# Hybrid layer: recurrent unit, top-k sparse attention, paged decode, gated FFN

A Trainium2 kernel in raw Bass, and a series of changes to it. Each change is traced through the code, then its result is given.

The kernel runs one layer for 1024 prompt tokens and 8 decode tokens, kept feature-major as 8 blocks of 1032 columns. It normalizes and modulates the input, projects it, runs a recurrent branch and a top-256 selected attention branch with paged decode, mixes both through an output projection, and ends with a gated FFN of 11 passes. Large products split each operand into a high and a low float32r part, and weight units rotate through three slots of `wraw`, `wH` and `wL`. The five engines run separate instruction streams, and counting semaphores with drains order every shared buffer and PSUM bank. In the FFN loop `s_sg`, `s_af`, `s_dn` and `s_dne` each start at one, so a wait sits one above the plain count of finished steps.

## The inputs

The reference program's inputs, by name, type and shape:

~~~text
x_prompt: float32 [1, 1024, 1024]
x_sample: float32 [8, 1, 1024]
cache_k: float32 [1, 80, 128, 2, 64]
cache_v: float32 [1, 80, 128, 2, 64]
cache_ik: float32 [1, 80, 128, 64]
state_h: float32 [1, 8, 512]
state_conv: float32 [1, 8, 3, 512]
page_table: int32 [8, 8]
c_prompt: float32 [1, 1024]
c_sample: float32 [8, 1024]
ada_w: float32 [1, 1024, 6144]
ada_b: float32 [1, 6144]
ln1_g: float32 [1, 1024]
w_in: float32 [1, 1024, 2116]
conv_w: float32 [1, 4, 512]
conv_b: float32 [1, 512]
lru_wa: float32 [1, 8, 64, 64]
lru_ba: float32 [1, 512]
lru_wx: float32 [1, 8, 64, 64]
lru_bx: float32 [1, 512]
lru_lambda: float32 [1, 512]
q_norm_g: float32 [1, 64]
k_norm_g: float32 [1, 64]
gn_lru_g: float32 [1, 512]
gn_att_g: float32 [1, 512]
w_out: float32 [1, 1024, 1024]
ln2_g: float32 [1, 1024]
w_gate: float32 [1, 1024, 2816]
w_up: float32 [1, 1024, 2816]
w_down: float32 [1, 2816, 1024]
~~~

## The kernel

This version passes the check below. Parts that the changes do not touch are left out, as marked.

~~~python
from contextlib import ExitStack
import numpy as np
import concourse.bass as bass
from concourse import mybir
P = 128
ALU = mybir.AluOpType
ACT = mybir.ActivationFunctionType
AX = mybir.AxisListType
F32 = mybir.dt.float32
F32R = mybir.dt.float32r
BF16 = mybir.dt.bfloat16
I32 = mybir.dt.int32
D = 1024
KD = D // P
T = 1024
NB = 8
NTOK = T + NB
NCH = 3
CW = NTOK // NCH
TAIL = CW - NB
NTT = T // P
ALLT = NTT + 1
LRU = 512
LT = LRU // P
NH, NKV, HD = 8, 2, 64
GRP = NH // NKV
IH = 4
TOPK = 256
QK = NH * HD + NKV * HD
IQK = IH * HD + HD + IH
HALF = 8
PG = 8
NPOOL = 80
NKEY = PG * P + 1
DFF = 2816
FT = DFF // P
EPS = 1e-6
C_LRU = 8.0
SCALE = HD ** -0.5
NEG = -1.0e30
FIRST_SEL = TOPK // P
C_ID, C_CAUS, C_ONE, C_E4, C_E4T, C_M4, C_E8, C_E8T, C_ROPE = 0, 128, 256, 384, 416, 424, 428, 492, 500
C_ALL = C_ROPE + ALLT * 2 * HALF
V_LN1, V_LN2, V_CW, V_CB, V_BA, V_BX, V_LAM, V_GL, V_GA, V_ADA = 0, 8, 16, 32, 36, 40, 44, 48, 52, 56
V_ALL = 104
CHUNKS = [(1792, IQK), (1024, 384), (1408, 384)]
NU_LRU, NU_OUT = 8, 8
U_OUT = NU_LRU
U_FFN = NU_LRU + NU_OUT
FB = FT // 2
UPB = 6
SLOTS = 3
S_OFF = {}
# ... lines 54 to 57 left out
S_DEC = _o
S_ALL = _o + NKEY
SEL = [(i, P, P * (i + 1), S_OFF[i]) for i in range(FIRST_SEL, NTT)] + [(NTT, NB, NKEY, S_DEC)]
NSEL = len(SEL)
def halves(w):
    return [(a, min(512, w - a)) for a in range(0, w, 512)]
def build(nc, a, o):
    ctx = ExitStack()
    with ctx:
        def sb(name, shape, dt=F32):
            return ctx.enter_context(nc.sbuf_tensor(name, shape, dt))
        def sem(name):
            return ctx.enter_context(nc.semaphore(name))
# ... lines 71 to 102 left out
        RH, RP = base, base + 2 * KD * NTOK * 4
        size = 2 * KD * NTOK * 4 + 133504
        ctx.enter_context(nc.sbuf_tensor("arena", [P, size // 4], F32))
        def at(name, shape, off, dt=F32):
            return nc.alloc_sbuf_tensor_at(name, shape, dt, offset=off)
        A_X = RP + 100480
        hH = at("hH", [P, KD, NTOK], RH, F32R)
# ... lines 110 to 118 left out
        c_si = at("c_si", [1 + NB, D], RP + 90432)
        cT = at("cT", [P, KD, 1 + NB], RP + 94528)
        vrows = at("vrows", [V_ALL, P], RP + 94848)
        strows = at("strows", [P, P], RP + 95360)
# ... lines 123 to 128 left out
        cL = [at("cL0", [P, KD, 384], RP + 63904, F32R), at("cL1", [P, KD, 384], RP + 107776, F32R)]
        score = at("score", [P, S_ALL], RP + 39328)
        RING = RP + 60352
        wraw = [at(f"wraw{i}", [P, KD, P], RING + 4096 * i) for i in range(SLOTS)]
# ... lines 133 to 146 left out
        qsq = at("qsq", [P, ALLT, QK], Q5 + 8192)
        junk = at("junk", [P, S_ALL], RP + 27648, BF16)
        eqb = at("eqb", [P, NKEY], RP + 29760)
        preb = at("preb", [P, NKEY], RP + 33920)
# ... lines 151 to 158 left out
        lru_t = [at(f"lru{i}", [P, NTOK], RH + 43008 + 4160 * i) for i in range(4)]
        lrow = at("lrow", [80, P], RH + 59712)
        attT = at("attT", [P, ALLT, LT, P], RP)
        kpg = [at(f"kpg{i}", [P, PG, P], RH + 4096 * i) for i in range(2)]
# ... lines 163 to 182 left out
        ps = ctx.enter_context(nc.psum_tensor("ps", [P, 8, 512], F32))
        spill = nc.dram_tensor("x_feature_major", (P, KD, NTOK), F32).ap()
        def wide(b):
            return ps[:, b:b + 3, 0:CW]
        def cols(ap):
            return ap.rearrange("p (c n) -> p c n", c=NCH)
# ... lines 189 to 199 left out
        s_mt = sem("small_transposed")
        s_mte = sem("small_evacuated")
        s_exl = sem("exp_lambda")
        s_ikst = sem("index_keys_stored")
# ... lines 204 to 252 left out
        s_lt = sem("lasts_transposed")
        s_lte = sem("lasts_evacuated")
        s_kst = sem("k_stack")
        s_kt = sem("k_transposed")
# ... lines 257 to 300 left out
        s_l2 = sem("low2_ready")
        s_sg = sem("gate_silu")
        s_af = sem("ffn_product")
        s_aH = sem("ffn_high")
        s_aL = sem("ffn_low")
        s_dn = sem("down_product")
        s_dne = sem("down_added")
        s_yt = sem("y_transposed")
        s_yea = sem("y_evacuated")
        s_y = sem("y_final")
        s_yst = [sem(f"y_stored{i}") for i in range(2)]
        s_out = sem("outputs_stored")
        s_outs = sem("outputs_stored_pool")
        w_in = a["w_in"][0]
        gate_src = a["w_gate"][0].rearrange("(k p) n -> p k n", p=P)
        up_src = a["w_up"][0].rearrange("(k p) n -> p k n", p=P)
        out_src = a["w_out"][0].rearrange("(k p) n -> p k n", p=P)
        in_src = w_in.rearrange("(k p) n -> p k n", p=P)
        ada_src = a["ada_w"][0].rearrange("(k p) n -> p k n", p=P)
        N_OUT = [0]
        block = ctx.enter_context(nc.Block())
        @block.sync
        def _(sp):
# ... lines 324 to 347 left out
            for j, (c0, w) in enumerate(CHUNKS):
                if j == 0:
                    sp.wait_ge(s_modk, 12)
                    sp.wait_ge(s_mte, 3)
                if j == 2:
                    sp.wait_ge(s_cL, 1)
# ... lines 354 to 368 left out
            sp.wait_ge(s_pja, 19)
            sp.wait_ge(s_pjv, 13)
            sp.dma_start(o["v_prompt"][0, 0].rearrange("(t p) k d -> p t (k d)", p=P),
                         vt[:, 0:NTT, :]).then_inc(s_kvst, 16)
            sp.dma_start(o["v_sample"][0].rearrange("b t k d -> (b t) (k d)"), vt[0:NB, NTT, :]).then_inc(s_kvst, 16)
            sp.wait_ge(s_qkr, 1)
            sp.dma_start(o["k_prompt"][0, 0].rearrange("(t p) k d -> p t (k d)", p=P),
                         qk[:, 0:NTT, NH * HD:QK]).then_inc(s_kvst, 16)
            sp.dma_start(o["k_sample"][0].rearrange("b t k d -> (b t) (k d)"),
                         qk[0:NB, NTT, NH * HD:QK]).then_inc(s_kvst, 16)
            sp.dma_start(o["conv_sample"][0, :, 0:2, :], a["state_conv"][0, :, 1:3, :]).then_inc(s_out, 16)
            def load_unit(u, src, first=False):
                if u >= SLOTS:
                    sp.wait_ge(s_wL, u - SLOTS + 1)
                sp.dma_start(wraw[u % SLOTS][:], src).then_inc(s_wr[u % SLOTS], 16)
            sp.wait_ge(s_dsc, 1)
            sp.wait_ge(s_qkr, 1)
            for u in range(NU_LRU):
                c0 = (u // 2) * P + (u % 2) * LRU
                load_unit(u, in_src[:, :, c0:c0 + P])
            for n in range(6):
                load_unit(U_OUT + n, out_src[:, :, n * P:(n + 1) * P])
            sp.wait_ge(s_lte, 1)
            sp.dma_start(o["h_prompt"][0, 0].rearrange("(c f) -> c f", f=P), lrow[0:4, :]).then_inc(s_out, 16)
            sp.dma_start(o["h_sample"][0].rearrange("b (c f) -> (b c) f", f=P), lrow[4:36, :]).then_inc(s_out, 16)
            sp.dma_start(o["conv_prompt"][0, 0].rearrange("i (c f) -> (i c) f", f=P),
                         lrow[36:48, :]).then_inc(s_out, 16)
            sp.dma_start(o["conv_sample"][0, :, 2, :].rearrange("b (c f) -> b c f", f=P),
                         lrow[48:80, :]).then_inc(s_out, 16)
            sp.wait_ge(s_ote, NTT)
            for b in range(NB):
                if b >= 2:
                    sp.wait_ge(s_dkt, b - 1)
                for g in range(PG):
                    page = sp.value_load(pt_sb[0:1, b * PG + g:b * PG + g + 1], min_val=0, max_val=NPOOL - 1)
                    sp.dma_start(kpg[b % 2][:, g, :],
                                 a["cache_k"][0][bass.ds(page, 1)].rearrange("a s k d -> (a s) (k d)")
                                 ).then_inc(s_kpg[b % 2], 16)
            for b in range(NB):
                if b >= 2:
                    sp.wait_ge(s_dpu, b - 1)
                for g in range(PG):
                    page = sp.value_load(pt_sb[0:1, b * PG + g:b * PG + g + 1], min_val=0, max_val=NPOOL - 1)
                    sp.dma_start(vpg[b % 2][:, g, :],
                                 a["cache_v"][0][bass.ds(page, 1)].rearrange("a s k d -> (a s) (k d)")
                                 ).then_inc(s_vpg[b % 2], 16)
            for n in range(6, NU_OUT):
                load_unit(U_OUT + n, out_src[:, :, n * P:(n + 1) * P])
            sp.wait_ge(s_gL, 8)
            sp.wait_ge(s_spill, 16)
            sp.dma_start(xT[:], spill).then_inc(s_xback, 16)
            with sp.Fori(0, FB) as i:
                for k in range(UPB):
                    u = U_FFN + k
                    sp.wait_ge(s_wL, i * UPB + (u - SLOTS + 1))
                    if k < 4:
                        m = (gate_src, up_src)[k % 2]
                        src = m[:, :, bass.ds(i * (2 * P) + (k // 2) * P, P)]
                        sp.dma_start(wraw[u % SLOTS][:], src).then_inc(s_wr[u % SLOTS], 16)
                    else:
                        src = a["w_down"][0][bass.ds(i * (2 * P) + (k - 4) * P, P), :]
                        sp.dma_start(wraw[u % SLOTS][:].rearrange("p k n -> p (k n)"), src
                                     ).then_inc(s_wr[u % SLOTS], 16)
            for i in range(ALLT):
                sp.wait_ge(s_yea, 2 * i + 2)
                if i < NTT:
                    sp.dma_start(o["y_prompt"][0, i * P:(i + 1) * P, :], yo[i % 2][:]).then_inc(s_yst[i % 2], 16)
                else:
                    sp.dma_start(o["y_sample"].rearrange("b t d -> (b t) d"),
                                 yo[i % 2][0:NB, :]).then_inc(s_yst[i % 2], 16)
            sp.wait_ge(s_yst[0], 16 * 5)
            sp.wait_ge(s_yst[1], 16 * 4)
            sp.wait_ge(s_ikst, 16 * 2)
            sp.wait_ge(s_kvst, 16 * 4)
            sp.wait_ge(s_out, 16 * 5)
        @block.gpsimd
        def _(pool):
# ... lines 446 to 469 left out
        def _(act):
            A = nc.scalar.activation
# ... lines 472 to 479 left out
            act.wait_ge(s_xtv, 8)
            act.wait_ge(s_mte, 3)
            A(sp2[:, 0, :], sp2[:, 0, :], ACT.Exp, scale=-1.0).then_inc(s_exl, 1)
            for d in range(KD):
# ... lines 484 to 493 left out
            def chunk_high(j):
                w = CHUNKS[j][1]
                act.wait_ge(s_craw[j % 2], 16 * (j // 2 + 1))
                if j == 0:
                    act.wait_ge(s_l, KD + 1)
                if j == 1:
                    act.wait_ge(s_spill, 16)
                if j == 2:
                    act.wait_ge(s_pj, 9)
                nc.scalar.copy(cH[j % 2][:, :, 0:w], craw[j % 2][:, :, 0:w]).then_inc(s_cH, 1)
# ... lines 504 to 556 left out
            def high(u):
                s = u % SLOTS
                act.wait_ge(s_wr[s], 16 * (u // SLOTS + 1))
                if u >= SLOTS:
                    act.wait_ge(s_un, u - SLOTS + 1)
                nc.scalar.copy(wH[s][:], wraw[s][:]).then_inc(s_wH, 1)
            high(0)
            act.wait_ge(s_qkr, 1)
            for u in range(NU_LRU):
# ... lines 566 to 570 left out
                else:
                    A(cols(gel[:, c, :]), wide(3), ACT.Gelu_apprx_tanh).then_inc(s_lev, 1)
            high(U_OUT + 1)
            high(U_OUT + 2)
            for c in range(LT):
                xc, ga, gg, gt = lru_t
# ... lines 577 to 592 left out
            def q_high(i):
                act.wait_ge(s_kt, NTT) if i == 0 else act.wait_ge(s_qt, i)
                nc.scalar.copy(stk[:, :, 0, :].bitcast(F32R),
                               qk[:, i, 0:NH * HD].rearrange("p (h d) -> p h d", h=NH)).then_inc(s_qs, 1)
            def q_evac(i):
                act.wait_ge(s_qt, i + 1)
                if i >= 1:
                    act.wait_ge(s_lg, NH * i)
                nc.scalar.copy(qT[:], ps[:, 4:6, :].rearrange("p b (h t) -> p (b h) t", h=4)).then_inc(s_qte, 1)
# ... lines 602 to 618 left out
                s = b % 2
                nc.scalar.copy(kbT[s][:, 0:1024], ps[:, 4:6, :].rearrange("p b n -> p (b n)")).then_inc(s_dke, 1)
                if b == 0:
                    act.wait_ge(s_dqe, 2)
                nc.scalar.copy(kbT[s][:, 1024:1025], knew[:, b:b + 1]).then_inc(s_dke, 1)
            act.wait_ge(s_dmx, 1)
            A(dlg[:], dlg[:], ACT.Exp, bias=dsm[:, 1:2], scale=SCALE, accum_out=dsm[:, 2:3]).then_inc(s_dex, 1)
            for n in range(8):
                if n >= 2:
                    act.wait_ge(s_gsu, n - 1)
                c = n % 4
                if n < 4:
                    if n == 0:
                        act.wait_ge(s_dat, 4)
                    A(nsq[n % 2][:], gel[:, c, :], ACT.Square).then_inc(s_gsq, 2)
                else:
                    A(nsq[n % 2][:, 0:T].rearrange("p (t n) -> p t n", t=NTT), attT[:, 0:NTT, c, :],
                      ACT.Square).then_inc(s_gsq, 1)
                    A(nsq[n % 2][:, T:NTOK], attT[:, NTT, c, 0:NB], ACT.Square).then_inc(s_gsq, 1)
            act.wait_ge(s_gv, 2)
            A(nr[0][:], nr[0][:], ACT.Sqrt).then_inc(s_gr, 1)
            A(nr[1][:], nr[1][:], ACT.Sqrt).then_inc(s_gr, 1)
            act.wait_ge(s_out, 16 * 5)
            for n in range(8):
                act.wait_ge(s_gt, n + 1)
                nc.scalar.copy(mixH[:, n, :], nt[:]).then_inc(s_gH, 1)
            for u in range(U_OUT + 3, U_FFN):
                high(u)
            for d in range(KD):
                if d == 0:
                    act.wait_ge(s_res, KD + 1)
                if d >= 2:
                    act.wait_ge(s_su2, d - 1)
                A(nsq[d % 2][:], xT[:, d, :], ACT.Square).then_inc(s_sq2, 1)
            act.wait_ge(s_v2, 1)
            A(nr[0][:], nr[0][:], ACT.Sqrt).then_inc(s_r2, 1)
            for d in range(KD):
                act.wait_ge(s_t2, d + 1)
                A(h2H[:, d, 0:T], nt[:, 0:T], ACT.Identity, bias=mod[:, 24 + d, 0:1]).then_inc(s_h2, 1)
            act.wait_ge(s_t2, KD + 1)
            nc.scalar.copy(h2H[:, :, T:NTOK], samp[:]).then_inc(s_h2, 1)
            act.drain().then_inc(s_sg, 1)
            with act.Fori(0, FB) as i:
                def high_ffn(k):
                    u = U_FFN + k
                    s = u % SLOTS
                    act.wait_ge(s_wr[s], i * 32 + 16 * (u // SLOTS + 1))
                    act.wait_ge(s_un, i * UPB + (u - SLOTS + 1))
                    nc.scalar.copy(wH[s][:], wraw[s][:]).then_inc(s_wH, 1)
                high_ffn(0)
                high_ffn(1)
                for f in range(2):
                    act.wait_ge(s_un, i * UPB + (U_FFN + 2 * f + 1))
                    act.wait_ge(s_af, i * 2 + (f + 1))
                    A(cols(sg[:]), wide(0), ACT.Silu).then_inc(s_sg, 1)
                    high_ffn(2 + 2 * f)
                    high_ffn(3 + 2 * f)
                    act.wait_ge(s_af, i * 2 + (f + 2))
                    if f == 0:
                        act.wait_ge(s_dn, i * 24 + 1)
                    nc.scalar.copy(aH[:, f, :], af[:]).then_inc(s_aH, 1)
            for i in range(ALLT):
                m = P if i < NTT else NB
                act.wait_ge(s_yt, 2 * i + 1)
                if i >= 2:
                    act.wait_ge(s_yst[i % 2], 16 * (i // 2))
                nc.scalar.copy(yo[i % 2][0:m, 0:512], ps[0:m, 2 * (i % 2), :]).then_inc(s_yea, 1)
                act.wait_ge(s_yt, 2 * i + 2)
                nc.scalar.copy(yo[i % 2][0:m, 512:D], ps[0:m, 2 * (i % 2) + 1, :]).then_inc(s_yea, 1)
        @block.vector
        def _(dve):
            V = nc.vector
            def stt(out, in0, scalar, in1, op0, op1):
                return V.scalar_tensor_tensor(out=out, in0=in0, scalar=scalar, in1=in1, op0=op0, op1=op1)
            for g in range(1, 16, 2):
                dve.wait_ge(s_tr, g + 1)
                i, hf = g // 2, g % 2
                V.tensor_copy(xT[:, 4 * hf:4 * hf + 4, i * P:(i + 1) * P],
                              ps[:, g % 4, :].rearrange("p (k t) -> p k t", k=4)).then_inc(s_xtv, 1)
            dve.wait_ge(s_mt, 1)
            V.tensor_copy(xT[:, :, T:NTOK], ps[:, 4, 0:64].rearrange("p (k b) -> p k b", k=KD)).then_inc(s_mte, 1)
            dve.wait_ge(s_mt, 2)
            V.tensor_copy(cT[:], ps[:, 7, 0:72].rearrange("p (k b) -> p k b", k=KD)).then_inc(s_mte, 1)
            dve.wait_ge(s_mt, 3)
            V.tensor_copy(vec[:], ps[:, 5, 0:V_ALL])
            V.tensor_copy(stT[:], ps[:, 5, 128:256])
            V.tensor_copy(gqk[:], ps[:, 5, 256:384].rearrange("p (g d) -> p g d", g=2))
            dve.drain()
            lam = vec[:, V_LAM:V_LAM + LT]
            stt(sp2[:, 0, :], lam, -1.0, lam, ALU.mult, ALU.max).then_inc(s_mte, 1)
            dve.wait_ge(s_modk, 12)
            V.tensor_tensor(mod[:], ps[:, 6, 0:432].rearrange("p (g b) -> p g b", b=1 + NB),
                            vec[:, V_ADA:V_ADA + 48].unsqueeze(2).to_broadcast([P, 48, 1 + NB]), ALU.add)
            dve.drain()
            def gains(row, scale_at):
                V.tensor_scalar(g1p[:], mod[:, scale_at:scale_at + KD, :], 1.0, None, ALU.add)
                dve.drain()
                V.tensor_tensor(g1p[:], g1p[:], vec[:, row:row + KD].unsqueeze(2).to_broadcast([P, KD, 1 + NB]),
                                ALU.mult)
                dve.drain()
            gains(V_LN1, 8)
            dve.wait_ge(s_squ, KD)
            def variance(dst, banks, n):
                V.tensor_scalar(cols(dst), wide(banks), 1.0 / n, EPS, ALU.mult, ALU.add)
            variance(rb[:], 0, D)
            dve.drain().then_inc(s_var, 1)
            dve.wait_ge(s_rt, 1)
            def modulated(rr, t, high_t, low_t, shift_at, s_t, s_h, s_l):
                V.reciprocal(rr[:], rr[:])
                dve.drain()
                for d in range(KD):
                    stt(t[:, 0:T], xT[:, d, 0:T], g1p[:, d, 0:1], rr[:, 0:T], ALU.mult, ALU.mult).then_inc(s_t, 1)
                    dve.wait_ge(s_h, d + 1)
                    stt(low_t[:, d, 0:T], t[:, 0:T], mod[:, shift_at + d, 0:1], high_t[:, d, 0:T].bitcast(F32),
                        ALU.add, ALU.subtract).then_inc(s_l, 1)
                    dve.drain()
                V.tensor_tensor(samp[:], xT[:, :, T:NTOK], g1p[:, :, 1:], ALU.mult)
                dve.drain()
                V.tensor_tensor(samp[:], samp[:], rr[:, T:NTOK].unsqueeze(1).to_broadcast([P, KD, NB]), ALU.mult)
                dve.drain()
                V.tensor_tensor(samp[:], samp[:], mod[:, shift_at:shift_at + KD, 1:], ALU.add).then_inc(s_t, 1)
                dve.wait_ge(s_h, KD + 1)
                V.tensor_tensor(low_t[:, :, T:NTOK], samp[:], high_t[:, :, T:NTOK].bitcast(F32),
                                ALU.subtract).then_inc(s_l, 1)
# ... lines 743 to 784 left out
            for i in range(NTT):
# ... lines 786 to 793 left out
                if i >= FIRST_SEL:
                    w = P * (i + 1)
                    sc = score[:, S_OFF[i]:S_OFF[i] + w]
                    for h in range(IH):
                        g = IH * (i - FIRST_SEL) + h
# ... lines 799 to 822 left out
            dve.wait_ge(s_dsc, 1)
            V.tensor_copy(score[0:NB, S_DEC:S_DEC + 1024], ps[0:NB, 4:6, :].rearrange("p b n -> p (b n)"))
            V.tensor_copy(score[0:NB, S_DEC + 1024:S_DEC + 1025], ps[0:NB, 6, 0:1])
            dve.wait_ge(s_qsq, 1)
            V.tensor_reduce(rstd[:], qsq[:].rearrange("p t (h d) -> p t h d", h=NH + NKV), AX.X, ALU.add)
            dve.drain()
            V.tensor_scalar(rstd[:], rstd[:], 1.0 / HD, EPS, ALU.mult, ALU.add).then_inc(s_qv, 1)
            dve.wait_ge(s_qr, 1)
            V.reciprocal(rstd[:], rstd[:])
            dve.drain()
            for i in range(ALLT):
                v = qk[:, i, :].rearrange("p (h d) -> p h d", h=NH + NKV)
                V.tensor_tensor(v, v, rstd[:, i, :].unsqueeze(2).to_broadcast([P, NH + NKV, HD]), ALU.mult)
            dve.drain()
            for i in range(ALLT):
                v = qk[:, i, :].rearrange("p (h d) -> p h d", h=NH + NKV)
                for g, (h0, h1) in enumerate(((0, NH), (NH, NH + NKV))):
                    V.tensor_tensor(v[:, h0:h1, :], v[:, h0:h1, :],
                                    gqk[:, g, :].unsqueeze(1).to_broadcast([P, h1 - h0, HD]), ALU.mult)
            dve.drain()
            rotate(qk, 0, NH + NKV)
            V.memset(keyK[:], 0)
            V.memset(keyX[:], 0)
            V.memset(keyC[:], -2147483648)
            V.memset(bit[:], 0x40000000)
            dve.drain().then_inc(s_qkr, 1)
            def count(op, thr):
                for n, (i, m, w, off) in enumerate(SEL):
                    V.tensor_scalar(junk[0:m, off:off + w], score[0:m, off:off + w], thr[0:m, n:n + 1].bitcast(F32), 0.0,
                                    op, ALU.add, accum_out=cnt[0:m, n:n + 1])
                dve.drain()
            def take():
                V.tensor_scalar(keep[:], cnt[:], float(TOPK), None, ALU.is_ge)
                dve.drain()
                V.copy_predicated(keyK[:], keep[:], keyC[:])
                dve.drain()
            dve.wait_ge(s_ikst, 32)
            count(ALU.is_ge, keyX)
            take()
            V.tensor_scalar(keyM[:], keyK[:], 31, None, ALU.arith_shift_right)
            dve.drain()
            V.tensor_scalar(keyM[:], keyM[:], -1, -2147483648, ALU.bitwise_xor, ALU.bitwise_or)
            dve.drain()
            with dve.Fori(0, 31) as _i:
                V.tensor_scalar(keyC[:], keyK[:], bit[:, 0:1], None, ALU.bitwise_or)
                stt(keyX[:], keyK[:], bit[:, 0:1], keyM[:], ALU.bitwise_or, ALU.bitwise_xor)
                dve.drain()
                V.tensor_scalar(bit[:], bit[:], 1, None, ALU.logical_shift_right)
                count(ALU.is_ge, keyX)
                take()
            V.tensor_tensor(keyX[:], keyK[:], keyM[:], ALU.bitwise_xor)
# ... lines 874 to 876 left out
            dve.drain()
            for n, (i, m, w, off) in enumerate(SEL):
                thr = keyX[0:m, n:n + 1].bitcast(F32)
                sc = score[0:m, off:off + w]
                e, p = eqb[0:m, 0:w], preb[0:m, 0:w]
                V.tensor_scalar(e, sc, thr, None, ALU.is_equal)
                dve.drain()
                V.tensor_tensor_scan(p, e, e, 0.0, ALU.add, ALU.max)
                dve.drain()
                stt(e, p, cnt[0:m, n:n + 1], e, ALU.is_le, ALU.mult)
                dve.drain()
                stt(p, sc, thr, e, ALU.is_gt, ALU.add)
                dve.drain()
                V.tensor_scalar(sc, p, 1.0, -NEG, ALU.subtract, ALU.mult)
# ... lines 891 to 954 left out
            dve.wait_ge(s_lt, 1)
            V.tensor_copy(lrow[:], ps[0:80, 3, 0:P]).then_inc(s_lte, 1)
            kst = stk[:].rearrange("p h r d -> p (h r d)").rearrange("p (s k r c d) -> p s k r c d", s=2, k=NKV, r=2, c=2)
            for i in range(NTT):
# ... lines 959 to 969 left out
            def probs_evac(g):
                i = g // NH
                dve.wait_ge(s_ptt, g + 1)
                if g >= 2:
                    dve.wait_ge(s_pv, g - 1)
                V.tensor_copy(pT[g % 2][:, 0:i + 1, :],
                              ps[:, 4:6, :].rearrange("p b (k t) -> p (b k) t", k=4)[:, 0:i + 1, :]
                              ).then_inc(s_pte, 1)
            def heads(i):
                dve.wait_ge(s_ex, NH * (i + 1))
                V.reciprocal(rinv[:], rsum[:])
                dve.wait_ge(s_pv, NH * (i + 1))
                dve.drain()
                V.tensor_tensor(ob[:].rearrange("p (h d) -> p h d", h=NH),
                                ps[:, 6 + i % 2, :].rearrange("p (h d) -> p h d", h=NH),
                                rinv[:].unsqueeze(2).to_broadcast([P, NH, HD]), ALU.mult).then_inc(s_ob, 1)
            for i in range(NTT):
# ... lines 987 to 991 left out
                for h in range(NH):
# ... lines 993 to 998 left out
                    if i >= FIRST_SEL:
                        V.tensor_tensor(lg[s][:, 0:w], src[:, 0:w], score[:, S_OFF[i]:S_OFF[i] + w], ALU.add)
                    else:
                        if w > P:
# ... lines 1003 to 1070 left out
            for n in range(KD):
                dve.wait_ge(s_un, U_OUT + n + 1)
                b0 = 3 * (n % 2)
                g1 = mod[:, 16 + n, 0:1]
                x3 = cols(xT[:, n, :])
                stt(x3[:, 0:2, :], ps[:, b0:b0 + 2, 0:CW], g1, x3[:, 0:2, :], ALU.mult, ALU.add)
                stt(x3[:, 2, 0:TAIL], ps[:, b0 + 2, 0:TAIL], g1, x3[:, 2, 0:TAIL], ALU.mult, ALU.add)
                V.tensor_copy(samp[:, n, :], ps[:, b0 + 2, TAIL:CW])
                dve.drain().then_inc(s_res, 1)
            def sample_residual(gate_at, src):
                V.tensor_tensor(src[:], src[:], mod[:, gate_at:gate_at + KD, 1:], ALU.mult)
                dve.drain()
                V.tensor_tensor(xT[:, :, T:NTOK], xT[:, :, T:NTOK], src[:], ALU.add)
                dve.drain()
            sample_residual(16, samp)
            dve.drain().then_inc(s_res, 1)
            dve.wait_ge(s_su2, KD)
            variance(nr[0][:], 0, D)
            dve.drain()
            V.memset(samp2[:], 0.0).then_inc(s_v2, 1)
            dve.wait_ge(s_r2, 1)
            modulated(nr[0], nt, h2H, h2L, 24, s_t2, s_h2, s_l2)
            dve.drain()
            dve.drain().then_inc(s_af, 1)
            dve.drain().then_inc(s_dne, 1)
            with dve.Fori(0, FB) as i:
                for f in range(2):
                    dve.wait_ge(s_sg, i * 2 + (f + 2))
                    dve.wait_ge(s_un, i * UPB + (U_FFN + 2 * f + 2))
                    V.tensor_tensor(cols(af[:]), wide(3), cols(sg[:]), ALU.mult).then_inc(s_af, 1)
                    dve.wait_ge(s_aH, i * 2 + (f + 1))
                    V.tensor_tensor(aL[:, f, :], af[:], aH[:, f, :].bitcast(F32), ALU.subtract).then_inc(s_aL, 1)
                    dve.drain()
                for n in range(KD):
                    for c in range(NCH):
                        q = n * NCH + c
                        w = CW if c < 2 else TAIL
                        dve.wait_ge(s_dn, i * 24 + (q + 2))
                        xp = xT[:, n, c * CW:c * CW + w]
                        ins = stt(xp, ps[:, 6 + q % 2, 0:w], mod[:, 40 + n, 0:1], xp, ALU.mult, ALU.add)
                        if c == 2:
                            ins = V.tensor_tensor(samp2[:, n, :], samp2[:, n, :], ps[:, 6 + q % 2, TAIL:CW], ALU.add)
                            dve.drain().then_inc(s_dne, 1)
                        else:
                            ins.then_inc(s_dne, 1)
                dve.drain()
            sample_residual(40, samp2)
            dve.drain().then_inc(s_y, 1)
        @block.tensor
        def _(pe):
            mm, tr = pe.matmul, pe.transpose
            pe.wait_ge(s_const, 16)
            for i in range(NTT):
                pe.wait_ge(s_x[i], 16)
                for hf in range(2):
                    g = 2 * i + hf
                    if g >= 4:
                        pe.wait_ge((s_xta, s_xtv)[g % 2], (g - 4) // 2 + 1)
                    for k in range(4):
                        ins = tr(ps[:, g % 4, k * P:(k + 1) * P], xin[:, i, (4 * hf + k) * P:(4 * hf + k + 1) * P],
# ... lines 1131 to 1142 left out
            mm(ps[:, 5, 256:384], ones[0:1, :], grow[0:1, :], start=True, stop=True).then_inc(s_mt, 1)
            pe.wait_ge(s_mte, 2)
            for j in range(12):
                pe.wait_ge(s_ada[j % 4], 16 * (j // 4 + 1))
                for q in range(4):
                    g = 4 * j + q
                    for k in range(KD):
                        ins = mm(ps[:, 6, g * 9:g * 9 + 9], ada[j % 4][:, k, q * P:(q + 1) * P], cT[:, k, :],
                                 start=(k == 0), stop=(k == KD - 1))
                ins.then_inc(s_modk, 1)
            def stats(src, ready, used, b0, n, first=0, per=1):
                for d in range(n):
                    pe.wait_ge(ready, per * (first + d + 1))
                    for c in range(NCH):
                        ins = mm(ps[:, b0 + c, 0:CW], ones, src[(first + d) % 2][:, c * CW:(c + 1) * CW],
                                 start=(d == 0), stop=(d == n - 1))
                    ins.then_inc(used, 1)
# ... lines 1160 to 1217 left out
            def decode_index(b):
                pe.wait_ge(s_die, 2 * (b + 1))
                if b == 0:
                    pe.wait_ge(s_diw, 2)
                for c, (n0, n) in enumerate(halves(NKEY)):
                    ins = mm(ps[0:32, c, 0:n], iqb[:].rearrange("p b k -> p (b k)")[:, 32 * b:32 * b + 32],
                             ikb[b % 2][:, n0:n0 + n], start=(b == 0), stop=(b == NB - 1))
                return ins
# ... lines 1226 to 1240 left out
            def unit(u, hi, lo, b0):
                s = u % SLOTS
                for k in range(KD):
                    for c in range(NCH):
                        cc = slice(c * CW, (c + 1) * CW)
                        dst = ps[:, b0 + c, 0:CW]
                        mm(dst, wH[s][:, k, :], hi[:, k, cc], start=(k == 0), stop=False)
                        mm(dst, wH[s][:, k, :], lo[:, k, cc], start=False, stop=False)
                        ins = mm(dst, wL[s][:, k, :], hi[:, k, cc], start=False, stop=(k == KD - 1))
                ins.then_inc(s_un, 1)
# ... lines 1251 to 1279 left out
            pe.wait_ge(s_kte, NTT)
            pe.wait_ge(s_lte, 1)
            def logits(g):
                i, h = g // NH, g % NH
# ... lines 1284 to 1299 left out
            def transposed(g):
                i = g // NH
                pe.wait_ge(s_ex, g + 1)
                if g >= 1:
                    pe.wait_ge(s_pte, g)
                for k in range(i + 1):
                    ins = tr(ps[:, 4 + k // 4, (k % 4) * P:(k % 4 + 1) * P], lg[g % 2][:, k * P:(k + 1) * P], ident)
                ins.then_inc(s_ptt, 1)
            def mixed(g):
                i, h = g // NH, g % NH
                kv = h // GRP
                pe.wait_ge(s_pte, g + 1)
                if h == 0 and i >= 2:
                    pe.wait_ge(s_ote, i - 1)
                for k in range(i + 1):
                    ins = mm(ps[:, 6 + i % 2, h * HD:(h + 1) * HD], pT[g % 2][:, k, :],
                             vt[:, k, kv * HD:(kv + 1) * HD], start=(k == 0), stop=(k == i))
                ins.then_inc(s_pv, 1)
# ... lines 1318 to 1334 left out
            for c, (n0, n) in enumerate(halves(NKEY)):
                ins = mm(ps[0:64, c, 0:n], consts[0:NB, C_E8:C_E8 + 64], score[0:NB, S_DEC + n0:S_DEC + n0 + n],
                         start=True, stop=False)
            ins.then_inc(s_dlg, 1)
            def decode_logits(b):
                pe.wait_ge(s_dke, 2 * (b + 1))
                for c, (n0, n) in enumerate(halves(NKEY)):
                    ins = mm(ps[0:64, c, 0:n], qb[:].rearrange("p b k -> p (b k)")[:, 64 * b:64 * b + 64],
                             kbT[b % 2][:, n0:n0 + n], start=False, stop=(b == NB - 1))
                ins.then_inc(s_dlg, 1)
# ... lines 1345 to 1356 left out
            for g in range(PG):
                tr(ps[:, 3, g * 64:(g + 1) * 64], dlg[:, g * P:(g + 1) * P], ident[0:64, 0:64])
            mm(ps[0:NB, 4, 0:64], consts[0:64, C_E8T:C_E8T + NB], ddg[:], start=True, stop=True).then_inc(s_dpt, 1)
            pe.wait_ge(s_dpe, 1)
            mm(ps[:, 5, 0:64], vt[0:NB, NTT, :], ptl[:], start=True, stop=False, skip_group_check=True)
            for b in range(NB):
                pe.wait_ge(s_vpg[b % 2], 16 * PG * (b // 2 + 1))
                for g in range(PG):
                    ins = mm(ps[:, 5, 8 * b:8 * b + 8], vpg[b % 2][:, g, :], dpT[:, g, 8 * b:8 * b + 8],
                             start=False, stop=(g == PG - 1), skip_group_check=True)
                ins.then_inc(s_dpu, 1)
            stats(nsq, s_gsq, s_gsu, 0, 4, first=0, per=2)
            stats(nsq, s_gsq, s_gsu, 3, 4, first=4, per=2)
            pe.wait_ge(s_gL, 8)
            for n in range(NU_OUT):
                u = U_OUT + n
                pe.wait_ge(s_wL, u + 1)
                if n >= 2:
                    pe.wait_ge(s_res, n - 1)
                unit(u, mixH, mixL, 3 * (n % 2))
            stats(nsq, s_sq2, s_su2, 0, KD)
            pe.wait_ge(s_l2, KD + 1)
            pe.sem_inc(s_dn, 1)
            with pe.Fori(0, FB) as i:
                for k in range(4):
                    u = U_FFN + k
                    pe.wait_ge(s_wL, i * UPB + (u + 1))
                    if k % 2 == 0:
                        pe.wait_ge(s_sg, i * 2 + (k // 2 + 1))
                    else:
                        pe.wait_ge(s_af, i * 2 + (k // 2 + 1))
                    unit(u, h2H, h2L, 3 * (k % 2))
                pe.wait_ge(s_wL, i * UPB + (U_FFN + 6))
                pe.wait_ge(s_aL, i * 2 + 2)
                for n in range(KD):
                    for c in range(NCH):
                        q = n * NCH + c
                        if q >= 2:
                            pe.wait_ge(s_dne, i * 24 + q)
                        else:
                            pe.wait_ge(s_dne, i * 24 + 1)
                        dst = ps[:, 6 + q % 2, 0:CW]
                        cc = slice(c * CW, (c + 1) * CW)
                        for f in range(2):
                            s = (U_FFN + 4 + f) % SLOTS
                            mm(dst, wH[s][:, n, :], aH[:, f, cc], start=(f == 0), stop=False)
                            mm(dst, wH[s][:, n, :], aL[:, f, cc], start=False, stop=False)
                            ins = mm(dst, wL[s][:, n, :], aH[:, f, cc], start=False, stop=(f == 1))
                        ins.then_inc(s_dn, 1)
                pe.wait_ge(s_dn, i * 24 + 25)
                for f in range(2):
                    pe.sem_inc(s_un, 1)
            pe.wait_ge(s_y, 1)
            for i in range(ALLT):
                m = P if i < NTT else NB
                for hf in range(2):
                    if i >= 2:
                        pe.wait_ge(s_yea, 2 * (i - 2) + hf + 1)
                    for k in range(4):
                        ins = tr(ps[0:m, 2 * (i % 2) + hf, k * P:(k + 1) * P], xT[:, 4 * hf + k, i * P:i * P + m],
                                 ident)
                    ins.then_inc(s_yt, 1)
_INS = ['x_prompt', 'x_sample', 'cache_k', 'cache_v', 'cache_ik', 'state_h', 'state_conv', 'page_table',
        'c_prompt', 'c_sample', 'ada_w', 'ada_b', 'ln1_g', 'w_in', 'conv_w', 'conv_b', 'lru_wa', 'lru_ba',
        'lru_wx', 'lru_bx', 'lru_lambda', 'q_norm_g', 'k_norm_g', 'gn_lru_g', 'gn_att_g', 'w_out', 'ln2_g',
        'w_gate', 'w_up', 'w_down']
_OUTS = [('y_prompt', (1, T, D)), ('y_sample', (NB, 1, D)),
         ('k_prompt', (1, 1, T, NKV, HD)), ('v_prompt', (1, 1, T, NKV, HD)), ('ik_prompt', (1, 1, T, HD)),
         ('h_prompt', (1, 1, LRU)), ('conv_prompt', (1, 1, 3, LRU)),
         ('k_sample', (1, NB, 1, NKV, HD)), ('v_sample', (1, NB, 1, NKV, HD)), ('ik_sample', (1, NB, 1, HD)),
         ('h_sample', (1, NB, LRU)), ('conv_sample', (1, NB, 3, LRU))]
def table():
    c = np.zeros((P, C_ALL), np.float32)
# ... lines 1430 to 1435 left out
    c[0:32, C_M4:C_M4 + 4] = np.tile(np.eye(4), (8, 1))
# ... lines 1437 to 1445 left out
def kernel(**inputs):
# ... lines 1447 to 1452 left out
    for name in _INS:
        x = _np.ascontiguousarray(inputs[name])
        arrays["in_" + name] = x
        ins[name] = nc.dram_tensor("in_" + name, x.shape, _mybir.dt.from_np(x.dtype), kind="ExternalInput").ap()
    x = table()
    arrays["in_consts"] = x
    ins["consts"] = nc.dram_tensor("in_consts", x.shape, _mybir.dt.from_np(x.dtype), kind="ExternalInput").ap()
    for name, shape in _OUTS:
        outs[name] = nc.dram_tensor("out_" + name, shape, _mybir.dt.float32, kind="ExternalOutput").ap()
# ... lines 1462 to 1465 left out
~~~

## The check

Each version is built for the chip and then run in the instruction-level simulator with its race detector on. The run must end, and the outputs must be finite and agree with the reference within bounds. A version can fail by a data race (a PSUM bank conflict among them), a semaphore race, a deadlock, NaN or inf, wrong values, a read of memory that it has not written, or a refusal by the build. The simulator fills memory that was never written with NaN and refuses most reads of bytes that still belong to an earlier tile.

## Change 1, to the kernel above

~~~diff
--- before.py
+++ after.py
@@ -657,7 +657,6 @@
                 A(h2H[:, d, 0:T], nt[:, 0:T], ACT.Identity, bias=mod[:, 24 + d, 0:1]).then_inc(s_h2, 1)
             act.wait_ge(s_t2, KD + 1)
             nc.scalar.copy(h2H[:, :, T:NTOK], samp[:]).then_inc(s_h2, 1)
-            act.drain().then_inc(s_sg, 1)
             with act.Fori(0, FB) as i:
                 def high_ffn(k):
                     u = U_FFN + k
@@ -669,13 +668,13 @@
                 high_ffn(1)
                 for f in range(2):
                     act.wait_ge(s_un, i * UPB + (U_FFN + 2 * f + 1))
-                    act.wait_ge(s_af, i * 2 + (f + 1))
+                    act.wait_ge(s_af, i * 2 + f)
                     A(cols(sg[:]), wide(0), ACT.Silu).then_inc(s_sg, 1)
                     high_ffn(2 + 2 * f)
                     high_ffn(3 + 2 * f)
-                    act.wait_ge(s_af, i * 2 + (f + 2))
+                    act.wait_ge(s_af, i * 2 + (f + 1))
                     if f == 0:
-                        act.wait_ge(s_dn, i * 24 + 1)
+                        act.wait_ge(s_dn, i * 24)
                     nc.scalar.copy(aH[:, f, :], af[:]).then_inc(s_aH, 1)
             for i in range(ALLT):
                 m = P if i < NTT else NB
@@ -1091,21 +1090,18 @@
             dve.wait_ge(s_r2, 1)
             modulated(nr[0], nt, h2H, h2L, 24, s_t2, s_h2, s_l2)
             dve.drain()
-            dve.drain().then_inc(s_af, 1)
-            dve.drain().then_inc(s_dne, 1)
             with dve.Fori(0, FB) as i:
                 for f in range(2):
-                    dve.wait_ge(s_sg, i * 2 + (f + 2))
+                    dve.wait_ge(s_sg, i * 2 + (f + 1))
                     dve.wait_ge(s_un, i * UPB + (U_FFN + 2 * f + 2))
                     V.tensor_tensor(cols(af[:]), wide(3), cols(sg[:]), ALU.mult).then_inc(s_af, 1)
                     dve.wait_ge(s_aH, i * 2 + (f + 1))
                     V.tensor_tensor(aL[:, f, :], af[:], aH[:, f, :].bitcast(F32), ALU.subtract).then_inc(s_aL, 1)
-                    dve.drain()
                 for n in range(KD):
                     for c in range(NCH):
                         q = n * NCH + c
                         w = CW if c < 2 else TAIL
-                        dve.wait_ge(s_dn, i * 24 + (q + 2))
+                        dve.wait_ge(s_dn, i * 24 + (q + 1))
                         xp = xT[:, n, c * CW:c * CW + w]
                         ins = stt(xp, ps[:, 6 + q % 2, 0:w], mod[:, 40 + n, 0:1], xp, ALU.mult, ALU.add)
                         if c == 2:
@@ -1376,15 +1372,14 @@
                 unit(u, mixH, mixL, 3 * (n % 2))
             stats(nsq, s_sq2, s_su2, 0, KD)
             pe.wait_ge(s_l2, KD + 1)
-            pe.sem_inc(s_dn, 1)
             with pe.Fori(0, FB) as i:
                 for k in range(4):
                     u = U_FFN + k
                     pe.wait_ge(s_wL, i * UPB + (u + 1))
                     if k % 2 == 0:
-                        pe.wait_ge(s_sg, i * 2 + (k // 2 + 1))
+                        pe.wait_ge(s_sg, i * 2 + k // 2)
                     else:
-                        pe.wait_ge(s_af, i * 2 + (k // 2 + 1))
+                        pe.wait_ge(s_af, i * 2 + k // 2)
                     unit(u, h2H, h2L, 3 * (k % 2))
                 pe.wait_ge(s_wL, i * UPB + (U_FFN + 6))
                 pe.wait_ge(s_aL, i * 2 + 2)
@@ -1392,9 +1387,9 @@
                     for c in range(NCH):
                         q = n * NCH + c
                         if q >= 2:
-                            pe.wait_ge(s_dne, i * 24 + q)
+                            pe.wait_ge(s_dne, i * 24 + (q - 1))
                         else:
-                            pe.wait_ge(s_dne, i * 24 + 1)
+                            pe.wait_ge(s_dne, i * 24)
                         dst = ps[:, 6 + q % 2, 0:CW]
                         cc = slice(c * CW, (c + 1) * CW)
                         for f in range(2):
@@ -1403,7 +1398,7 @@
                             mm(dst, wH[s][:, n, :], aL[:, f, cc], start=False, stop=False)
                             ins = mm(dst, wL[s][:, n, :], aH[:, f, cc], start=False, stop=(f == 1))
                         ins.then_inc(s_dn, 1)
-                pe.wait_ge(s_dn, i * 24 + 25)
+                pe.wait_ge(s_dn, i * 24 + 24)
                 for f in range(2):
                     pe.sem_inc(s_un, 1)
             pe.wait_ge(s_y, 1)
~~~

The change removes the starting increments of `s_sg`, `s_af`, `s_dne` and `s_dn`, lowers the waits on them in the FFN loop by one, and drops the `dve.drain()` after the `aL` subtraction. Two things are to be checked: whether every lowered wait still names the increment its data depends on, and whether the `aL` read of `af` is ordered before the next write of `af`.

`s_sg` and `s_af` rise twice per pass, `s_dn` and `s_dne` 24 times (8 × 3). With no starting increments, the product for `f` waits for `s_sg` at `i * 2 + (f + 1)`, the count of its own `Silu`. The `aH` copy waits for its own product. The `s_dn` wait at `i * 24 + (q + 1)` is group `q` itself, and `s_dne` at `i * 24 + (q - 1)` covers group `q - 2`, the previous user of that bank. Every lowered wait names the right increment.

`af` is one buffer. The vector engine queues the `f = 0` subtraction, which reads `af[:]`, and then the `f = 1` product, which writes `cols(af[:])`. Between them stand two waits: `s_sg`, raised by the second `Silu`, and `s_un`, raised by the fourth unit. Neither depends on the subtraction. Its own increment, `s_aL`, is awaited in the printed lines only by the tensor engine, ahead of the down products. The Trainium skill's VectorE page says the flush between two vector instructions is no data fence, so the write of `af` is unordered against that read.

Verdict: it fails with a data race.

Result: the version failed with a data race.

~~~text
RaceCondition: Single-core race (core 0)
WRITE(af_148) without proper synchronization with prior op READ(af_148) which is DVE instruction #1133, but this WRITE is only synchronized with DVE instructions through #1132.
Prior Instruction I-5477 : DVE TensorTensor wait:S[ffn_high]>=R[DVE_tmp_5467] out=[dt.float32r@aL_146_set:[[2064, 128], [1, 1032]]] in=[dt.float32@af_148_set:[[1032, 128], [1, 1032]], dt.float32@aH_145_set:[[2064, 128], [1, 1032]]] op=AluOpType.subtract  update:S[ffn_low]++1
Current Instruction I-5484 : DVE TensorTensor wait:S[unit_used]>=R[DVE_tmp_5481] out=[dt.float32@af_148_set:[[1032, 128], [1, 1032]]] in=[dt.float32@ps_set+1536:[[4096, 128], [512, 3], [1, 344]], dt.float32@sg_147_set:[[1032, 128], [1, 1032]]] op=AluOpType.mult  update:S[ffn_product]++1
~~~

## Change 2, to the kernel above

~~~diff
--- before.py
+++ after.py
@@ -657,7 +657,6 @@
                 A(h2H[:, d, 0:T], nt[:, 0:T], ACT.Identity, bias=mod[:, 24 + d, 0:1]).then_inc(s_h2, 1)
             act.wait_ge(s_t2, KD + 1)
             nc.scalar.copy(h2H[:, :, T:NTOK], samp[:]).then_inc(s_h2, 1)
-            act.drain().then_inc(s_sg, 1)
             with act.Fori(0, FB) as i:
                 def high_ffn(k):
                     u = U_FFN + k
@@ -669,13 +668,13 @@
                 high_ffn(1)
                 for f in range(2):
                     act.wait_ge(s_un, i * UPB + (U_FFN + 2 * f + 1))
-                    act.wait_ge(s_af, i * 2 + (f + 1))
+                    act.wait_ge(s_af, i * 2 + f)
                     A(cols(sg[:]), wide(0), ACT.Silu).then_inc(s_sg, 1)
                     high_ffn(2 + 2 * f)
                     high_ffn(3 + 2 * f)
-                    act.wait_ge(s_af, i * 2 + (f + 2))
+                    act.wait_ge(s_af, i * 2 + (f + 1))
                     if f == 0:
-                        act.wait_ge(s_dn, i * 24 + 1)
+                        act.wait_ge(s_dn, i * 24)
                     nc.scalar.copy(aH[:, f, :], af[:]).then_inc(s_aH, 1)
             for i in range(ALLT):
                 m = P if i < NTT else NB
@@ -1091,11 +1090,9 @@
             dve.wait_ge(s_r2, 1)
             modulated(nr[0], nt, h2H, h2L, 24, s_t2, s_h2, s_l2)
             dve.drain()
-            dve.drain().then_inc(s_af, 1)
-            dve.drain().then_inc(s_dne, 1)
             with dve.Fori(0, FB) as i:
                 for f in range(2):
-                    dve.wait_ge(s_sg, i * 2 + (f + 2))
+                    dve.wait_ge(s_sg, i * 2 + (f + 1))
                     dve.wait_ge(s_un, i * UPB + (U_FFN + 2 * f + 2))
                     V.tensor_tensor(cols(af[:]), wide(3), cols(sg[:]), ALU.mult).then_inc(s_af, 1)
                     dve.wait_ge(s_aH, i * 2 + (f + 1))
@@ -1105,7 +1102,7 @@
                     for c in range(NCH):
                         q = n * NCH + c
                         w = CW if c < 2 else TAIL
-                        dve.wait_ge(s_dn, i * 24 + (q + 2))
+                        dve.wait_ge(s_dn, i * 24 + (q + 1))
                         xp = xT[:, n, c * CW:c * CW + w]
                         ins = stt(xp, ps[:, 6 + q % 2, 0:w], mod[:, 40 + n, 0:1], xp, ALU.mult, ALU.add)
                         if c == 2:
@@ -1376,15 +1373,14 @@
                 unit(u, mixH, mixL, 3 * (n % 2))
             stats(nsq, s_sq2, s_su2, 0, KD)
             pe.wait_ge(s_l2, KD + 1)
-            pe.sem_inc(s_dn, 1)
             with pe.Fori(0, FB) as i:
                 for k in range(4):
                     u = U_FFN + k
                     pe.wait_ge(s_wL, i * UPB + (u + 1))
                     if k % 2 == 0:
-                        pe.wait_ge(s_sg, i * 2 + (k // 2 + 1))
+                        pe.wait_ge(s_sg, i * 2 + k // 2)
                     else:
-                        pe.wait_ge(s_af, i * 2 + (k // 2 + 1))
+                        pe.wait_ge(s_af, i * 2 + k // 2)
                     unit(u, h2H, h2L, 3 * (k % 2))
                 pe.wait_ge(s_wL, i * UPB + (U_FFN + 6))
                 pe.wait_ge(s_aL, i * 2 + 2)
@@ -1392,9 +1388,9 @@
                     for c in range(NCH):
                         q = n * NCH + c
                         if q >= 2:
-                            pe.wait_ge(s_dne, i * 24 + q)
+                            pe.wait_ge(s_dne, i * 24 + (q - 1))
                         else:
-                            pe.wait_ge(s_dne, i * 24 + 1)
+                            pe.wait_ge(s_dne, i * 24)
                         dst = ps[:, 6 + q % 2, 0:CW]
                         cc = slice(c * CW, (c + 1) * CW)
                         for f in range(2):
@@ -1403,7 +1399,7 @@
                             mm(dst, wH[s][:, n, :], aL[:, f, cc], start=False, stop=False)
                             ins = mm(dst, wL[s][:, n, :], aH[:, f, cc], start=False, stop=(f == 1))
                         ins.then_inc(s_dn, 1)
-                pe.wait_ge(s_dn, i * 24 + 25)
+                pe.wait_ge(s_dn, i * 24 + 24)
                 for f in range(2):
                     pe.sem_inc(s_un, 1)
             pe.wait_ge(s_y, 1)
~~~

The change removes the starting increments of `s_sg`, `s_af`, `s_dne` and `s_dn` and lowers every wait on them inside the FFN loops by one. Two things are to be checked: whether each engine's first-pass waits, some now for zero, still admit only work whose inputs are ready, and whether the `s_dne` waits hold each bank `6 + q % 2` until its previous contents are read.

Ahead of the loop the tensor engine waits for `s_l2 >= KD + 1`, raised after `variance` has read banks 0 to 2 and the residual of `n = 7` banks 3 to 5. The waits for zero before units 16 and 17 thus admit writes to free banks. Unit 18 waits for `s_sg >= 1`, the first `Silu`; unit 19 for `s_af >= 1`, the first product. The `Silu` has `s_un >= 17`, the product `s_sg >= 1` and `s_un >= 18`, the `aH` copy `s_af >= 1`. `s_dn >= 0` suffices there, since no down product has read `aH`. Each later pass adds 2, 6 (`s_un`) or 24 to target and count alike.

`s_dne` rises 24 times per pass in order of `q`. Group `q >= 2` waits for `i * 24 + (q - 1)`, evacuations 0 to `q - 2`, and `q - 2` used bank `6 + q % 2` last. Groups 0 and 1 wait for `i * 24`, the whole previous pass; in pass 0 the vector engine's earlier reads of those banks lie ahead of `s_l2`. At `c == 2` two instructions read the bank, and the increment sits on the `dve.drain()` behind both.

Verdict: it passes the check.

Result: the version passed the check.

## Change 3, to the kernel above

~~~diff
--- before.py
+++ after.py
@@ -1403,7 +1403,7 @@
                             mm(dst, wH[s][:, n, :], aL[:, f, cc], start=False, stop=False)
                             ins = mm(dst, wL[s][:, n, :], aH[:, f, cc], start=False, stop=(f == 1))
                         ins.then_inc(s_dn, 1)
-                pe.wait_ge(s_dn, i * 24 + 25)
+                pe.wait_ge(s_dn, i * 24 + 24)
                 for f in range(2):
                     pe.sem_inc(s_un, 1)
             pe.wait_ge(s_y, 1)
~~~

The change lowers by one the tensor engine's own `s_dn` wait that precedes the two `pe.sem_inc(s_un, 1)` at the end of each FFN pass. Two things are to be checked: whether the last down-product group has finished reading its `wH` and `wL` slots when `s_un` rises, and whether the count that `s_dn` holds at that point matches the new target in every pass.

The last group, `q = 23` (`n = 7`, `c = 2`), reads `wH` and `wL` in slot 2 for `f = 0` (20 % 3) and slot 0 for `f = 1` (21 % 3). The two `pe.sem_inc(s_un, 1)` are standalone increments with no matmul attached. The Trainium skill's PSUM page says that a sequencer increment can fire while a matmul is in flight. Only the `s_dn` wait in front of them can show that group 23 is done.

`pe.sem_inc(s_dn, 1)` sets `s_dn` to 1 before the loop, and each pass adds 24. In pass `i` the count is `24i + 24` when group 22 ends and `24i + 25` when group 23 ends. The new target is met one group early in every pass.

In pass 0 the first `sem_inc` then lifts `s_un` from 20 to 21 with group 23 outstanding. In pass 1 `high_ffn(1)`, unit 17 in slot 2, waits for 6 + 15 = 21 and copies into `wH[2]` while group 23 reads it.

Verdict: it fails with a data race.

Result: the version failed with a data race.

~~~text
RaceCondition: Single-core race (core 0)
WRITE(wH2_83) without proper synchronization with prior op READ(wH2_83) which is PE instruction #4083, but this WRITE is only synchronized with PE instructions through #4081.
Prior Instruction I-10362 :  PE Matmult out=[dt.float32@ps_set+3584:[[4096, 128], [1, 344]]] in=[dt.float32r@aL_146_set+688:[[2064, 128], [1, 344]], dt.float32r@wH2_83_set+896:[[1024, 128], [1, 128]]] start_tensor_calc=False stop_tensor_calc=False tile_size=(128, 128) tile_position=(0, 0) 
Current Instruction I-3797 : ACT TensorCopy wait:S[unit_used]>=R[Activation_tmp_3794] out=[dt.float32r@wH2_83_set:[[1024, 128], [1, 1024]]] in=[dt.float32@wraw2_80_set:[[1024, 128], [1, 1024]]]  update:S[unit_high]++1
~~~
